# A change to a kernel

A Trainium2 kernel in Tile. Each change is traced through the code before it is run; then its result is given, and at the end why.

## The inputs

From the reference program:

~~~python
D_MODEL = 1024
BATCH = 1
SEQ = 512
DEPTH = 2
N_HEADS_A = 4
HEAD_DIM_A = 128
WIDTH_A = N_HEADS_A * HEAD_DIM_A
CONV_A = 4
CHUNK = 64
SSM_WIDTH = 512
SSM_GROUP = 16
N_GROUPS = SSM_WIDTH // SSM_GROUP
SSM_STATE = 64
D_IN_AB = 4 * WIDTH_A + 2 * N_HEADS_A + SSM_WIDTH
D_MIX_AB = WIDTH_A + SSM_WIDTH
POOL_WINDOWS = (2, 4, 8, 16)
POOL_GROUP = D_MODEL // len(POOL_WINDOWS)
MEM_LEN = 256
N_HEADS_X = 4
HEAD_DIM_X = D_MODEL // N_HEADS_X
D_FF = 2816
CONV_FFN = 3
RMS_EPS = 1e-6
N_EVEN = (DEPTH + 1) // 2
N_ODD = DEPTH // 2
kernel_name = "hybrid_deltanet_s5_pool_decoder"
~~~

The reference program's inputs, by name, type and shape:

~~~text
x: float32 [1, 512, 1024]
mem: float32 [1, 256, 1024]
norm_mix_g: float32 [2, 1024]
norm_xa_g: float32 [2, 1024]
norm_ffn_g: float32 [2, 1024]
norm_mem_g: float32 [1024]
norm_final_g: float32 [1024]
w_in_ab: float32 [1, 1024, 2568]
conv_qkv_a: float32 [1, 4, 1536]
a_log_a: float32 [1, 4]
dt_bias_a: float32 [1, 4]
onorm_g_a: float32 [1, 128]
ssm_lambda_re: float32 [1, 32, 64]
ssm_lambda_im: float32 [1, 32, 64]
ssm_b_re: float32 [1, 32, 64, 16]
ssm_b_im: float32 [1, 32, 64, 16]
ssm_c_re: float32 [1, 32, 16, 64]
ssm_c_im: float32 [1, 32, 16, 64]
ssm_d: float32 [1, 32, 16]
ssm_log_dt: float32 [1, 32]
w_glu_b: float32 [1, 512, 512]
b_glu_b: float32 [1, 512]
w_out_ab: float32 [1, 1024, 1024]
pool_w: float32 [1, 4, 256, 256]
pool_scale: float32 [1, 1024]
xa_wq: float32 [2, 1024, 1024]
xa_wkv: float32 [2, 1024, 2048]
xa_wo: float32 [2, 1024, 1024]
ffn_w_up: float32 [2, 1024, 5632]
ffn_conv: float32 [2, 3, 5632]
ffn_w_down: float32 [2, 2816, 1024]
~~~

## The kernel

This version passes the check below. Parts that the changes do not touch are left out, as marked.

~~~python
import math
from contextlib import ExitStack
from itertools import chain
import numpy as np
import concourse.bass as bass
import concourse.bacc as bacc
import concourse.tile as tile
from concourse import mybir
from concourse.bass_utils import run_bass_kernel_spmd
from concourse.masks import make_identity
F32 = mybir.dt.float32
F32R = mybir.dt.float32r
I32 = mybir.dt.int32
AF = mybir.ActivationFunctionType
ALU = mybir.AluOpType
AX = mybir.AxisListType
T = 512
D = 1024
KT = D // 128
MEM = 256
DFF = 2816
FT = DFF // 128
GROUPS = ((0, 8), (8, 16), (16, 22))
WINDOWS = (2, 4, 8, 16)
EPS = 1e-6
SMALL = {}
_c = 0
for _n, _w in (
    ("g_mix", 16), ("g_xa", 16), ("g_ffn", 16), ("g_mem", 8), ("g_final", 8),
    ("conv", 48), ("ffn_conv", 2 * 2 * FT * 3), ("pool_scale", 8),
    ("onorm", 1), ("b_glu", 4), ("ssm_d", 16), ("a_log", 4), ("dt_bias", 4),
    ("lam_re", 16), ("lam_im", 16), ("log_dt", 16),
# ... lines 33 to 35 left out
NSMALL = _c
MIX = """
k0 k3 ba rs k1 rb bt k2 kc1 kc2 su3 su0 kc0 kc3 qp3 ssk gc eg vp1 rg su1 sw0 rk dec1 dec0 kh1 sw1 vp3 kh2 st0 dec3
dec2 kh0 su2 am2 am0 am1 kh3 sc0 vt3 am3 i i i i i i vp0 st1 vp2 sc1 i sy0 i i i i i gp1 gp3 i sw2 i gp2 qp1 i i i i
vt1 qp2 qp0 gp0 i ea0 sy1 i vt2 i qk1 i st2 i i qk0 i ea1 i i i i i i i i i i ea2 ea3 i mem qk2 kt2 eb2 qk3 ya0 ya1 B
ya3 B eb3 sc2 ya2 eb1 eb0 sw3 xa0 xa3 xa2 B xa1 yb0 yb3 yb2 yb1 B kt1 xb0 vt0 kt0 B xb2 B W2 sy2 xb1 xb3 B kt3 B B U0
U2 U1 B U3 W1 W0 B cs0 W3 co0 cw1 B co1 B B cs1 B B cw2 st3 cs2 B cw3 sc3 co3 co2 B B ld so B sy3 B B rr B B yo2 B B B
B yo3 yo1 gu0 B yo0 gu1 gu2 B gu3 B B
""".split()
POOL = (5, 6, 9, 10, 12, 13, 14, 15, 20, 21, 22, 23, 24, 27, 28, 29, 36)
class Net:
    def __init__(self, tc, A, ctx):
        self.tc, self.nc, self.A = tc, tc.nc, A
        nc = self.nc
        P = lambda name, bufs, **k: ctx.enter_context(tc.tile_pool(name=name, bufs=bufs, **k))
        self.cp = P("cp", 1)
        self.wp = P("wp", 1)
        self.ap_ = P("ap", 56)
        self.sc = None
        self.tp = P("tp", 8)
        self.zp = P("zp", 4)
        self.rp = P("rp", 2)
        self.dp = P("dp", 4, space=bass.MemoryType.DRAM)
        self.n = 0
        self.units = []
        self.pool_units = ()
        self.area = None
        self.tset = "n"
        self.prepped = {}
        self.loaded = {}
        self.ui = 0
        self.small = self.cp.tile([128, NSMALL], F32, name="small")
        o, w = SMALL["g_mix"]
        nc.scalar.dma_start(self.small[:, o : o + w], A["small"][:, o : o + w])
        self.ident = self.cp.tile([128, 128], F32, name="ident")
        make_identity(nc, self.ident)
        self.ones = self.cp.tile([128, 128], F32, name="ones")
        nc.gpsimd.memset(self.ones, 1.0)
    def behind(self, ins, gate):
        self.tc.add_manual_dep(ins.ins, gate.ins.name, mybir.DependencyInfo(mybir.DependencyClass.NoSync, mybir.DependencyReason.DATA), reason="order")
    def sm(self, name, i=0, n=1):
        o, w = SMALL[name]
        return self.small[:, o + i : o + i + n]
    def nm(self, s):
        self.n += 1
        return f"{s}_{self.n}"
    def t(self, dt=F32, s="t", shape=(128, T)):
        return self.ap_.tile(list(shape), dt, tag="a", name=self.nm(s))
    def tiny(self, n, s="y", dt=F32):
        return self.tp.tile([128, n], dt, tag=f"{self.tset}{n}", name=self.nm(s))
    def dram(self, s):
        return self.dp.tile([128, 4, 128], F32, tag=s, name=self.nm(s))
    def column(self, n, s="y"):
        if self.area is None:
            return self.tiny(n, s)
        if self.cur + n > 1024:
            self.cur = 0
        self.cur += n
        return self.area[:, self.cur - n : self.cur]
    def psum(self, s="ps", shape=(128, 512)):
        return self.ps.tile(list(shape), F32, tag="ps", name=self.nm(s))
    LOOK = 2
    PAD = 8
    def _load(self, i):
        if i not in self.loaded:
            src = self.units[i]
            self.loaded[i] = self.wp.tile([128, src.shape[1]], F32, tag="raw", bufs=3, name=self.nm("raw"))
            self.nc.sync.dma_start(self.loaded[i], src)
    def _prep(self, i):
        nc = self.nc
        self._load(i)
        raw = self.loaded[i]
        n = raw.shape[1]
        H = self.wp.tile([128, n], F32R, tag="wh", bufs=4, name=self.nm("wh"))
        L = self.wp.tile([128, n], F32R, tag="wl", bufs=4, name=self.nm("wl"))
        nc.scalar.copy(H, raw)
        if i in self.pool_units:
            nc.scalar.activation(L, raw, AF.Copy, scale=-1.0)
            nc.gpsimd.dma_start(L, self.units[i], accum_op=ALU.add)
        else:
            nc.vector.tensor_tensor(L, raw, H.bitcast(F32), ALU.subtract)
        self.prepped[i] = (H, L)
    def first(self, N, src):
        nc = self.nc
        n = self.units[0].shape[1] // 2
        for i in range(2):
            self.loaded[i] = self.wp.tile([128, 2 * n], F32, tag="raw", bufs=3, name=self.nm("raw"))
            self.prepped[i] = tuple(self.wp.tile([128, 2 * n], F32R, tag=q, bufs=4, name=self.nm(q)) for q in ("wh", "wl"))
        x = [self.t(F32, "x") for _ in range(KT)]
        def part(i, p):
            nc.sync.dma_start(self.loaded[i][:, p], self.units[i][:, p])
            H, L = self.prepped[i]
            nc.scalar.copy(H[:, p], self.loaded[i][:, p])
            nc.vector.tensor_tensor(L[:, p], self.loaded[i][:, p], H[:, p].bitcast(F32), ALU.subtract)
        halves = slice(0, n), slice(n, 2 * n)
        for k in range(KT):
            nc.sync.dma_start(x[k], src[k])
            if k in (0, 2):
                part(0, halves[k // 2])
            self.norm_tile(N, x[k], square=False)
        for k in range(KT):
            if k < 2:
                part(1, halves[k])
# ... lines 139 to 141 left out
    def w(self):
        i = self.ui
        for j in range(i, min(i + 1 + self.LOOK, len(self.units))):
            if j not in self.prepped:
                self._prep(j)
        for j in range(i, min(i + 3, len(self.units))):
            self._load(j)
        self.ui += 1
        return self.prepped[i]
    def mm3(self, ps, w, x, start, stop):
        mm = self.nc.tensor.matmul
        (wh, wl), (xh, xl) = w, x
        mm(ps, wh, xh, start=start, stop=False)
        mm(ps, wh, xl, start=False, stop=False)
        mm(ps, wl, xh, start=False, stop=stop)
    def split_from(self, src, s="hl", shape=(128, T)):
        H = self.t(F32R, s + "h", shape)
        L = self.t(F32R, s + "l", shape)
        self.nc.scalar.copy(H, src)
        self.nc.vector.tensor_tensor(L, src, H.bitcast(F32), ALU.subtract)
        return H, L
    def rsqrt(self, v, n, s="rs", out=None):
        nc = self.nc
        y = out if out is not None else self.tiny(n, s)
        t, q = (self.column(n, s + c) for c in "tq")
        u, hv = (self.tiny(n, s + c) for c in "uv")
        i = nc.vector
        c = math.sqrt(0.375)
# ... lines 170 to 177 left out
        return y
    def norm_begin(self, gname, gi, n=T, quick=False):
        return dict(g=gname, gi=gi, n=n, hl=[], ks=[], acc=None, cnt=0, sq=0, quick=quick)
    def norm_tile(self, N, x, split=True, hl=None, at=None, defer=None, square=True):
        nc = self.nc
        k = N["cnt"]
        at = k if at is None else at
        N["cnt"] += 1
        n = N["n"]
        if split:
            g = self.sm(N["g"], N["gi"] * KT + at)
            H, L = hl or (self.t(F32R, "xh", (128, n)), self.t(F32R, "xl", (128, n)))
            nc.scalar.activation(H, x, AF.Copy, scale=g)
            rest = lambda: nc.vector.scalar_tensor_tensor(L, x, g, H.bitcast(F32), ALU.mult, ALU.subtract)
            if defer is None:
                N["last"] = rest()
            else:
                defer.append(rest)
            N["hl"].append((H, L))
            N["ks"].append(at)
        if square:
            self.norm_square(N, x)
    def norm_square(self, N, x):
        nc = self.nc
        k = N["sq"]
        N["sq"] += 1
        sq = self.t(F32, "sq", (128, N["n"]))
        nc.scalar.activation(sq, x, AF.Square)
        if k == 0:
            N["acc"] = sq
        else:
            eng = nc.gpsimd if k < 6 and not N["quick"] else nc.vector
            eng.tensor_tensor(N["acc"], N["acc"], sq, ALU.add)
    def norm_end(self, N, eps=EPS, div=D):
        nc = self.nc
        nt = N["n"] // 128
        ps = self.psum("ss", (128, 4, 128))
        for c in range(nt):
            nc.tensor.transpose(ps[:, c, :], N["acc"][:, c * 128 : (c + 1) * 128], self.ident)
        v = self.tiny(nt, "ms")
        nc.vector.reduce_sum(v, ps[:, :nt, :], AX.X)
        nc.vector.tensor_scalar(v, v, 1.0 / div, eps, ALU.mult, ALU.add)
        N["r"] = self.cp.tile([128, nt], F32, name=self.nm("r"))
        self.rsqrt(v, nt, out=N["r"])
        return N["r"]
    def row(self, r, cols, s="rB", sb=True):
        nc = self.nc
        ps = self.psum("row")
        for j, c in enumerate(cols):
            nc.tensor.transpose(ps[:, j * 128 : (j + 1) * 128], r[:, c : c + 1].to_broadcast([128, 128]), self.ident)
        if not sb:
            return ps
        n = 128 * len(cols)
        B = self.t(F32, s, (128, n))
        nc.scalar.copy(B, ps[:, :n])
        return B
    def sel_const(self):
        self.sel = self.cp.tile([128, 32], F32R, name="sel")
        self.nc.vector.memset(self.sel.bitcast(F32), 0.0)
        for i in range(3):
            p = slice(32 * i, 32 * i + 32)
            self.nc.scalar.copy(self.sel[p, :], self.ident[p, p])
    def rows3(self, r, n):
        nc = self.nc
        v = nc.vector
        R = self.rp.tile([128, 128], F32, tag="R3", name=self.nm("R3"))
# ... lines 244 to 250 left out
        ps = self.psum("R3")
        nc.tensor.transpose(ps[:, :128], R, self.ident)
        RT = self.rp.tile([128, 128], F32R, tag="RT", name=self.nm("RT"))
        nc.scalar.copy(RT, ps[:, :128])
        return RT
    def rowr(self, RT, cols, add=None):
        ps = self.psum("row")
        mm = self.nc.tensor.matmul
        for j, c in enumerate(cols):
            o = ps[:, j * 128 : (j + 1) * 128]
            mm(o, self.sel[:, c : c + 1].to_broadcast([128, 128]), RT, start=True, stop=add is None)
            if add is not None:
                mm(o, self.identr, add, start=False, stop=True)
        return ps
    def mem_norm(self):
        nc = self.nc
        N = self.norm_begin("g_mem", 0, MEM, True)
        for q in range(2):
            H4, L4 = (self.zp.tile([128, 4, MEM], F32R, tag="z", name=self.nm("mz")) for _ in range(2))
            mem = self.wp.tile([128, 4 * MEM], F32, tag="raw", bufs=3, name=self.nm("mem"))
            nc.sync.dma_start(mem, self.A["memT"][q])
            for k in range(4):
                self.norm_tile(N, mem[:, k * MEM : (k + 1) * MEM], hl=(H4[:, k, :], L4[:, k, :]))
        return N
    def keys(self, ks, N):
        nc = self.nc
        held = []
# ... lines 278 to 303 left out
    def values(self, vs, N):
        nc = self.nc
        r = N["r"]
        for nb in range(2):
            pss = [self.psum("vp") for _ in range(2)]
            for q in range(4):
                w = self.w()
                for kk in range(2):
                    k = 2 * q + kk
                    sl = slice(kk * 512, (kk + 1) * 512)
                    for mt in range(2):
                        ms = slice(mt * 128, (mt + 1) * 128)
                        H, L = N["hl"][k]
# ... lines 317 to 319 left out
            for mt in range(2):
                H = self.t(F32R, "vh")
                L = self.t(F32R, "vl")
# ... lines 323 to 326 left out
    def attention(self, x, N, kv, after):
        nc = self.nc
        ks, vs = kv[:2]
        r16 = self.tp.tile([128, 4], F32, tag="r16", bufs=2, name=self.nm("r16"))
        os_ = []
        qs, ptok = [], {}
        def Q(u):
            qs.append(self.split_from(self.proj_ps(N), "q"))
            if u == 0:
                r = self.norm_end(N)
                nc.vector.tensor_scalar_mul(r16, r, 1.0 / 16.0)
# ... lines 338 to 362 left out
        def PT(h):
            pT = []
            for mt in range(2):
                ps = self.psum("pT")
                for c in range(4):
                    nc.tensor.transpose(ps[:, c * 128 : (c + 1) * 128], ptok[h][c // 2][:, c % 2, mt * 128 : (mt + 1) * 128], self.ident)
                pT.append(self.split_from(ps, "pt"))
            return pT
        def PV(h, pT):
            for d in range(2):
                ps = self.psum("pv")
                col = (h * 2 + d) * 128
                nb_, off = col // 512, col % 512
                for mt in range(2):
                    v = vs[nb_ * 2 + mt]
                    self.mm3(ps, (v[0][:, off : off + 128], v[1][:, off : off + 128]), pT[mt], mt == 0, mt == 1)
                os_.append(self.split_from(ps, "o"))
# ... lines 380 to 395 left out
        for _ in pj:
            pass
    def proj_residual(self, x, hl, after, lead, stages, end=KT):
        nc = self.nc
        pss = {}
        n = stages[-1]
        def part(m, a, b):
            if m not in pss:
                pss[m] = (self.w(), self.psum("op"))
            w, ps = pss[m]
            for k in range(a, b):
                sl = slice(k * 128, (k + 1) * 128)
                self.mm3(ps, (w[0][:, sl], w[1][:, sl]), hl[k], k == 0, k == n - 1)
            if b == n:
                nc.vector.tensor_tensor(x[m], ps, x[m], ALU.add)
                if after:
                    after(m)
        a = 0
        for b in stages:
            for m in range(lead):
                part(m, a, b)
                if b < n:
                    yield
            a = b
        for m in range(lead, end):
            part(m, 0, n)
            yield
    def last_residual(self, x, hl, N, out):
# ... lines 424 to 426 left out
        half = (slice(0, h), slice(h, T))
        xg, ws, ps, last, r, rB = {}, {}, {}, {}, {}, {}
        def whole(m):
            self.norm_tile(N, x[m], split=False)
            xg[m] = self.t(F32, "xg")
            nc.scalar.activation(xg[m], x[m], AF.Copy, scale=self.sm(N["g"], m))
# ... lines 433 to 452 left out
        def stats(e):
            pss = self.psum("ss")
            for c in range(2):
                sl = slice(c * 128, (c + 1) * 128)
                nc.tensor.matmul(pss[:, c : c + 1], acc[:, half[e]][:, sl], self.ones[:, 0:1], start=True, stop=False)
                nc.tensor.matmul(pss[:, c : c + 1], last[e][:, sl], self.ones[:, 0:1], start=False, stop=True)
            ms = self.tiny(2, "ms")
            v.tensor_scalar(ms, pss[:, :2], 1.0 / D, EPS, ALU.mult, ALU.add)
            r[e] = self.rsqrt(ms, 2)
        def row(e):
            p = self.row(r[e], range(2), sb=False)[:, :h]
            q = self.t(F32, "rB", (128, h))
            nc.scalar.copy(q, p)
            rB[e] = p, q
        def store(e):
            for ms, pool, queue in ((3,), 0, nc.sync), ((4, 5), 0, nc.sync), ((0, 1), 1, nc.scalar), ((6, 7), 0, nc.sync), ((2,), 1, nc.scalar):
                o = self.t(F32, "fo", (128, len(ms), h))
                for i, m in enumerate(ms):
                    if pool:
                        nc.gpsimd.tensor_tensor(o[:, i, :], xg[m][:, half[e]], rB[e][1], ALU.mult)
                    else:
                        v.scalar_tensor_tensor(o[:, i, :], x[m][:, half[e]], self.sm(N["g"], m), rB[e][0], ALU.mult, ALU.mult)
                q = queue if e else nc.sync
                q.dma_start(out[ms[0] : ms[-1] + 1, :, half[e]].rearrange("m p t -> p m t"), o)
        for m in range(4, KT):
            down(m, 0)
        down(4, 1)
# ... lines 480 to 489 left out
    def ffn(self, l, x, N, before_last, after):
        nc = self.nc
        rB = None
        hid = []
        def up(j, half):
            return self.proj_ps(N)
        def taps(j, half, ps):
            h = self.t(F32, "h")
            nc.vector.tensor_tensor(h, ps, rB, ALU.mult)
            c0 = ((l * 2 + half) * FT + j) * 3
            cw = lambda i: self.sm("ffn_conv", c0 + i)
            a = self.t(F32, "a")
            nc.scalar.activation(a, h, AF.Copy, scale=cw(2))
            nc.vector.scalar_tensor_tensor(a[:, 1:], h[:, : T - 1], cw(1), a[:, 1:], ALU.mult, ALU.add)
            nc.vector.scalar_tensor_tensor(a[:, 2:], h[:, : T - 2], cw(0), a[:, 2:], ALU.mult, ALU.add)
            if half == 0:
                nc.scalar.activation(a, a, AF.Silu)
            return a
        def join(g, v):
            nc.vector.tensor_tensor(g, g, v, ALU.mult)
            hid.append(self.split_from(g, "f"))
        for gi, (j0, j1) in enumerate(GROUPS):
            hid.clear()
            for j in range(j0, j1):
                p0 = up(j, 0)
                if rB is None:
# ... lines 516 to 518 left out
                    g = taps(j, 0, p0)
                else:
                    g = taps(j, 0, p0)
                    p1 = up(j, 1)
                v = taps(j, 1, p1)
                join(g, v)
            n = j1 - j0
            if gi == 2 and before_last:
                before_last()
            if l == 1 and gi == 2:
                self.last_residual(x, list(hid), *after)
                return
            for _ in self.proj_residual(x, list(hid), after if gi == 2 else None, 2, (n - 1, n)):
                pass
    def pool_mixer(self, x, N, bg, after):
        nc = self.nc
        ws = [self.w(), self.w()]
        for t in self.wb:
            nc.gpsimd.memset(t[:, :, : self.PAD], 0.0)
        def mm(m):
            gi, e = m // 2, m % 2
            w = ws[gi // 2]
            ps = self.psum("pl")
            for kk in range(2):
                o = (gi % 2) * 512 + kk * 256 + e * 128
                self.mm3(ps, (w[0][:, o : o + 128], w[1][:, o : o + 128]), N["hl"][gi * 2 + kk], kk == 0, kk == 1)
            return ps
        pss = {}
        order = (4, 5, 6, 7, 2, 3, 0, 1)
        for i, m in enumerate(order):
            if i == 4:
                r = self.norm_end(N)
            pss[m] = mm(m)
            if i >= 4:
                z = self.t(F32, "plz")
                nc.scalar.copy(z, pss[m])
                pss[m] = z
        rB = self.row(r, range(4))
        v = nc.vector
        defer = []
        for gi in (2, 3, 1, 0):
            win = WINDOWS[gi]
            at = lambda t, sh: t[:, :, self.PAD - sh : self.PAD - sh + T]
            z, ping, pong = self.wb
            for e in range(2):
                v.tensor_tensor(at(z, 0)[:, e, :], pss[2 * gi + e], rB, ALU.mult)
            cur, sh = z, 1
            while sh < win:
                v.tensor_tensor(at(ping, 0), at(cur, 0), at(cur, sh), ALU.add)
                cur, ping, pong = ping, pong, ping
                sh *= 2
            cur = at(cur, 0)
            v.tensor_tensor(cur[:, :, : win - 1], cur[:, :, : win - 1], self.cnt[:, gi : gi + 1, : win - 1].to_broadcast([128, 2, win - 1]), ALU.mult)
            for f in defer:
                f()
            defer = []
            v.scalar_tensor_tensor(cur, cur, 1.0 / win, at(z, 0), ALU.mult, ALU.subtract)
            for e in range(2):
                m = 2 * gi + e
                v.scalar_tensor_tensor(x[m], cur[:, e, :], self.sm("pool_scale", m), x[m], ALU.mult, ALU.add)
                after(m, defer)
            self.run(bg, 3)
        for f in defer:
            f()
    def run(self, bg, n=None):
        while n is None or n > 0:
            if next(bg, bg) is bg:
                return
            if n is not None:
                n -= 1
    def pool_consts(self):
        nc = self.nc
        self.cnt = self.cp.tile([128, 4, 16], F32, name="cnt")
        nc.gpsimd.memset(self.cnt, 1.0)
        for gi, win in enumerate(WINDOWS):
            for t in range(win - 1):
                nc.gpsimd.memset(self.cnt[:, gi, t : t + 1], float(win) / (t + 1))
    def exp_tiny(self, x, n, em1=False, gate=None):
        nc = self.nc
        v = nc.vector
        xc, r = (self.tiny(n, s) for s in ("ex", "er"))
        k, p = (self.column(n, s) for s in ("ek", "ep"))
        i = v.tensor_scalar(xc, x, -87.0, 87.0, ALU.max, ALU.min)
        if gate is not None:
            self.behind(i, gate)
        v.tensor_scalar(k, xc, 1.4426950408889634, 12582912.0, ALU.mult, ALU.add)
        v.tensor_scalar(k, k, 12582912.0, None, ALU.subtract)
        v.scalar_tensor_tensor(r, k, -0.693359375, xc, ALU.mult, ALU.add)
        v.scalar_tensor_tensor(r, k, 2.12194440e-4, r, ALU.mult, ALU.add)
# ... lines 608 to 610 left out
        v.tensor_scalar(xc.bitcast(I32), k, 127.0, 8388608.0, ALU.add, ALU.mult)
        o = self.tiny(n, "eo")
        if em1:
            v.tensor_mul(o, p, xc)
            v.scalar_tensor_tensor(o, xc, -1.0, o, ALU.add, ALU.add)
        else:
            v.scalar_tensor_tensor(o, p, 1.0, xc, ALU.add, ALU.mult)
        return o
    def log1p_tiny(self, e, n):
        v = self.nc.vector
        s, z = (self.tiny(n, q) for q in ("ls", "lz"))
        p = self.column(n, "lp")
        v.tensor_scalar(s, e, 2.0, None, ALU.add)
# ... lines 624 to 632 left out
    def dn_consts(self):
        nc = self.nc
        self.triu = self.cp.tile([128, 128], F32, name="triu")
        nc.gpsimd.memset(self.triu, 1.0)
        nc.gpsimd.affine_select(self.triu, self.triu, pattern=[[1, 128]], base=0, channel_multiplier=-1, compare_op=ALU.is_ge, fill=0.0)
        self.neg = self.cp.tile([128, 128], F32R, name="neg")
        self.identr = self.cp.tile([128, 128], F32R, name="identr")
        nc.scalar.activation(self.neg, self.triu, AF.Copy, bias=-8192.0, scale=8192.0)
        nc.scalar.copy(self.identr, self.ident)
    def proj_ps(self, N):
        w = self.w()
        ps = self.psum("in")
        for i, k in enumerate(N["ks"]):
            sl = slice(k * 128, (k + 1) * 128)
            self.mm3(ps, (w[0][:, sl], w[1][:, sl]), N["hl"][i], i == 0, i == KT - 1)
        return ps
    def scaled(self, ps, rB):
        self.nc.vector.tensor_tensor(ps, ps, rB, ALU.mult)
        return ps
    def conv_silu(self, h, ci):
        nc = self.nc
        a = self.t(F32, "cv")
        cw = lambda i: self.sm("conv", ci * 4 + i)
        nc.scalar.activation(a, h, AF.Copy, scale=cw(3))
        for sh in (1, 2, 3):
            nc.vector.scalar_tensor_tensor(a[:, sh:], h[:, : T - sh], cw(3 - sh), a[:, sh:], ALU.mult, ALU.add)
        nc.scalar.activation(a, a, AF.Silu)
        return a
    def square(self, x):
        sq = self.t(F32, "sq")
        self.nc.scalar.activation(sq, x, AF.Square)
        return sq
    def sumsq(self, squares):
        ps = self.psum("tr")
        for h, sq in enumerate(squares):
            for c in range(4):
                self.nc.tensor.matmul(ps[:, h * 4 + c : h * 4 + c + 1], sq[:, c * 128 : (c + 1) * 128], self.ones[:, 0:1], start=True, stop=True)
        return ps[:, : 4 * len(squares)]
    def mixer0(self, N, kv_out, x):
        nc = self.nc
        v = nc.vector
        CS = [slice(c * 128, (c + 1) * 128) for c in range(4)]
        b3 = lambda t: t.rearrange("p (c s) -> p c s", c=4)
        per = lambda: [None] * 4
        mp = lambda n, s: self.mp.tile([128, n], F32, name=s)
        wba = self.mp.tile([128, KT, 8], F32, name="wba")
        nc.sync.dma_start(wba, self.A["wba"].rearrange("p (k c) -> p k c", c=8))
        wb = self.zp.tile([128, KT, 128], F32R, tag="z", name="wb")
# ... lines 681 to 683 left out
        Zin = self.zp.tile([128, 32, 32], F32, tag="z", name=self.nm("Zin"))
# ... lines 685 to 690 left out
        D = {}
# ... lines 692 to 696 left out
        def k(h):
            kps[h] = self.proj_ps(N)
        def kc(h):
            kT[h] = self.conv_silu(self.scaled(kps[h], D["rB"]), 4 + h)
            sqk[h] = self.square(kT[h])
        def rs():
            D["r"] = self.norm_end(N)
            self.ssm_params(N["last"])
        def rb():
            D["rB"] = self.row(D["r"], range(4))
        def ba_():
            psb = self.psum("ba")
            for k in range(KT):
                for i in range(2):
                    nc.tensor.matmul(psb, wb[:, k, :], N["hl"][k][i], start=k + i == 0, stop=k == KT - 1 and i == 1)
            D["bf"] = self.t(F32, "bf")
            nc.scalar.copy(D["bf"], psb)
# ... lines 714 to 738 left out
        def vp(h):
            vT[h] = self.conv_silu(self.scaled(self.proj_ps(N), D["rB"]), 8 + h)
        def gp(h):
            gs[h] = self.t(F32, "gt")
            nc.scalar.activation(gs[h], self.scaled(self.proj_ps(N), D["rB"]), AF.Silu)
        def qp(h):
            qT[h] = self.conv_silu(self.scaled(self.proj_ps(N), D["rB"]), h)
            sqq[h] = self.square(qT[h])
        def ssk():
            va = self.tiny(16, "ssk")
            v.tensor_scalar(va, self.sumsq(sqk), EPS, None, ALU.add)
            self.rsqrt(va, 16, out=rkG[:, 0:16])
        def gc():
            psg = self.psum("G")
            nc.tensor.matmul(psg[:, 0:16], self.triu, g, start=True, stop=True)
            nc.tensor.matmul(psg[:, 16:32], self.ones, g, start=True, stop=True)
            v.tensor_copy(G3[:, 0:16], psg[:, 0:16])
            v.tensor_copy(G3[:, 32:48], psg[:, 16:32])
            v.tensor_tensor(G3[:, 16:32], G3[:, 32:48], G3[:, 0:16], ALU.subtract)
            v.tensor_copy(Gb[:, 0:16], G)
            v.tensor_copy(Gb[:, 16:32], beta)
        def rg():
            D["RG"] = self.rows3(Gb, 32)
        def eg():
            v.tensor_copy(eG3, self.exp_tiny(G3, 48))
            v.tensor_copy(rkG[:, 16:32], eG)
            v.tensor_copy(sKb, eG3[:, 16:32])
            v.tensor_mul(sK, beta, eG)
        def rk():
            D["Rk"] = self.rows3(rkG, 32)
        def dec(h):
            ps = self.rowr(D["RG"], range(4 * h, 4 * h + 4), self.neg)
            d = decT[h] = self.t(F32, "dec")
            for c in range(4):
                nc.scalar.activation(d[:, CS[c]], ps[:, CS[c]], AF.Relu, bias=G[:, 4 * h + c : 4 * h + c + 1], scale=-1.0)
            nc.scalar.activation(d, d, AF.Exp, scale=-1.0)
        def khat(h):
            ps = self.rowr(D["Rk"], range(4 * h, 4 * h + 4))
            v.tensor_tensor(kT[h], kT[h], ps, ALU.mult)
            ps = self.rowr(D["RG"], range(16 + 4 * h, 20 + 4 * h))
            Kb[h] = self.t(F32, "kb")
            v.tensor_tensor(Kb[h], kT[h], ps, ALU.mult)
        def amat(h):
            ps = self.psum("At")
            for c in range(4):
                nc.tensor.matmul(ps[:, CS[c]], kT[h][:, CS[c]], Kb[h][:, CS[c]], start=True, stop=True)
            a = At[h] = self.t(F32, "At")
            v.tensor_tensor(a, ps, decT[h], ALU.mult)
            for b in range(4):
                o = Zin[32 * b : 32 * b + 32, :, 4 * h : 4 * h + 4]
                i = b3(a)[32 * b : 32 * b + 32, :, 32 * b : 32 * b + 32]
                nc.scalar.copy(o.rearrange("p t c -> p c t"), i)
        def vtr(h):
            ps = self.psum("vt")
            for c in range(4):
                nc.tensor.transpose(ps[:, CS[c]], vT[h][:, CS[c]], self.ident)
            for c in range(4):
                hc = 4 * h + c
                nc.scalar.activation(vT[h][:, CS[c]], ps[:, CS[c]], AF.Copy, scale=beta[:, hc : hc + 1])
        def ktok(h):
            ps = self.psum("kt")
            for c in range(4):
                nc.tensor.transpose(ps[:, CS[c]], kT[h][:, CS[c]], self.ident)
            x1, x2 = Kbg[h], Kbar[h] = self.t(F32, "kbg"), self.t(F32, "kbar")
            for c in range(4):
                hc = 4 * h + c
                v.tensor_scalar_mul(x1[:, CS[c]], ps[:, CS[c]], sK[:, hc : hc + 1])
                nc.scalar.activation(x2[:, CS[c]], ps[:, CS[c]], AF.Copy, scale=sKb[:, hc : hc + 1])
        def qk(h):
            ps = self.psum("qk")
            for c in range(4):
                nc.tensor.matmul(ps[:, CS[c]], kT[h][:, CS[c]], qT[h][:, CS[c]], start=True, stop=True)
            a = decT[h]
            v.tensor_tensor(a, ps, a, ALU.mult)
            QK[h] = a
            sq = ssq[:, 4 * h : 4 * h + 4]
            v.tensor_scalar(sq, self.sumsq([sqq[h]]), EPS, None, ALU.add)
            ps = self.rowr(D["Rk"], range(16 + 4 * h, 20 + 4 * h))
            v.tensor_tensor(qT[h], qT[h], ps, ALU.mult)
        def invert():
            self.area = None
            X = self.px.tile([128, 32, 32], F32, tag="px", name=self.nm("X"))
            v.memset(X, 0.0)
            v.memset(X.rearrange("p t s -> p (t s)")[:, ::33], 1.0)
            Zt = self.zp.tile([128, 32, 32], F32, tag="z", name=self.nm("Zt"))
            v.transpose(Zt.rearrange("p t s -> p (t s)"), Zin.rearrange("p t m -> p (t m)"))
            tmp = self.zp.tile([128, 1024], F32, tag="z", name=self.nm("Xt"))
# ... lines 826 to 831 left out
            XT = tmp.rearrange("p (s t) -> p s t", s=32)
# ... lines 833 to 848 left out
        def i():
            if "inv" not in D:
                assert None not in At
                D["inv"] = invert()
            next(D["inv"])
        def block(h, lev):
            E = self.t(F32, "E")
            nc.gpsimd.memset(E, 0.0)
            w = 32 << lev
            for b in range(0, 128, 2 * w):
                p, q = slice(b, b + w), slice(b + w, b + 2 * w)
                nc.scalar.copy(b3(E)[p, :, q], b3(At[h])[p, :, q])
            return E
        def e0(h):
            assert D["inv"]
            E0[h] = block(h, 0)
        def e1(h):
            assert E0[h] is not None
            D["E1", h] = block(h, 1)
        def ystage(h, E):
            assert Xl[h] is not None
            ps = self.psum("Y")
            for c in range(4):
                nc.tensor.matmul(ps[:, CS[c]], E[:, CS[c]], Xl[h][:, CS[c]], start=True, stop=True)
            Y = self.t(F32, "Y")
            nc.scalar.copy(Y, ps)
            return Y
        def xstage(h, Y, both):
            p2 = self.psum("Xu")
            for c in range(4):
                nc.tensor.matmul(p2[:, CS[c]], Y[:, CS[c]], Xu[h][:, CS[c]], start=True, stop=True)
            if both:
                p1 = self.psum("Xl")
                for c in range(4):
                    nc.tensor.matmul(p1[:, CS[c]], Xu[h][:, CS[c]], Y[:, CS[c]], start=True, stop=True)
                v.tensor_tensor(Xl[h], Xl[h], p1, ALU.subtract)
            v.tensor_tensor(Xu[h], Xu[h], p2, ALU.subtract)
        def y0(h):
            Y0[h] = ystage(h, E0[h])
        def x0(h):
            xstage(h, Y0[h], True)
            D["x0", h] = True
        def y1(h):
            assert D["x0", h]
            Y1[h] = ystage(h, D["E1", h])
        def x1(h):
            xstage(h, Y1[h], False)
            D["x1", h] = True
        def uw(lst, h, a, b, s):
            assert D["x1", h]
            ps = self.psum(s)
            for c in range(4):
                nc.tensor.matmul(ps[:, CS[c]], a[:, CS[c]], b[:, CS[c]], start=True, stop=True)
            lst[h] = self.t(F32, s)
            nc.scalar.copy(lst[h], ps)
        def cw(c):
            pw = self.psum("wS")
            S = D["S", c - 1]
            for h in range(4):
                nc.tensor.matmul(pw[:, CS[h]], WT[h][:, CS[c]], S[:, CS[h]], start=True, stop=True)
            vn = self.t(F32, "vn")
            for h in range(4):
                v.tensor_tensor(vn[:, CS[h]], U[h][:, CS[c]], pw[:, CS[h]], ALU.subtract)
            D["vn", c] = [vn[:, CS[h]] for h in range(4)]
        def vns(c):
            return D["vn", c] if c else [U[h][:, CS[0]] for h in range(4)]
        def cs(c):
            pS = self.psum("S")
            for h in range(4):
                nc.tensor.matmul(pS[:, CS[h]], Kbar[h][:, CS[c]], vns(c)[h], start=True, stop=True)
            Sn = self.t(F32, "S")
            if c == 0:
                v.tensor_copy(Sn, pS)
            else:
                for h in range(4):
                    hc = 4 * h + c
                    v.scalar_tensor_tensor(Sn[:, CS[h]], D["S", c - 1][:, CS[h]], eGL[:, hc : hc + 1], pS[:, CS[h]], ALU.mult, ALU.add)
            D["S", c] = Sn
        def co(c):
            po = self.psum("o")
            for h in range(4):
                if c:
                    nc.tensor.matmul(po[:, CS[h]], D["S", c - 1][:, CS[h]], qT[h][:, CS[c]], start=True, stop=False)
                nc.tensor.matmul(po[:, CS[h]], vns(c)[h], QK[h][:, CS[c]], start=c == 0, stop=True)
            for h in range(4):
                if c == 0:
                    oT[h] = self.t(F32, "oT")
                nc.scalar.copy(oT[h][:, CS[c]], po[:, CS[h]])
            D["o", c] = True
        def so():
            assert all(D["o", c] for c in range(4))
            sso = self.sumsq([self.square(o) for o in oT])
            c_ = self.rsqrt(ssq, 16)
            v.tensor_scalar_mul(c_, c_, 128.0 ** -0.5)
            m2 = self.tiny(16, "m2")
            v.tensor_mul(m2, c_, c_)
            v.tensor_tensor(m2, m2, sso, ALU.mult)
            v.tensor_scalar(m2, m2, 1.0 / 128, EPS, ALU.mult, ALU.add)
            self.rsqrt(m2, 16, out=ro)
            v.tensor_mul(ro, ro, c_)
            D["ro"] = ro
        def rr():
            D["Ro"] = self.rows3(D["ro"], 16)
        def yo(h):
            ps = self.rowr(D["Ro"], range(4 * h, 4 * h + 4))
            a = self.t(F32, "ya")
            v.scalar_tensor_tensor(a, oT[h], self.sm("onorm"), gs[h], ALU.mult, ALU.mult)
            v.tensor_tensor(a, a, ps, ALU.mult)
            hl[h] = self.split_from(a, "mx")
        def sw_(j):
            sw[j] = self.ssm_weights(j)
        def su(j):
            us[j] = self.ssm_u(N, j, D["rB"])
        def sc(j):
            self.ssm_scan(j, us[j], sw[j])
        def sy(j):
            ys[j] = self.ssm_out(j, us[j], sw[j])
            gl[j] = self.split_from(ys[j], "gl", (128, 128, 4))
# ... lines 967 to 980 left out
        def mem():
            assert None not in Xl
            mem = self.mem_norm()
            kv_out.extend([[], [], mem])
            D["bg"] = chain(self.keys(kv_out[0], mem), self.values(kv_out[1], mem))
        def ld():
            for k in range(KT):
                x.append(self.t(F32, "x"))
                nc.sync.dma_start(x[k], self.A["xT"][k])
# ... lines 990 to 999 left out
    def ssm_params(self, gate):
# ... lines 1001 to 1007 left out
        kv = self.cp.tile([128, 4], F32, name="kvec")
# ... lines 1009 to 1048 left out
        self.lp = lp = self.mp.tile([128, 3, 16, 5], F32, name="lp")
# ... lines 1050 to 1054 left out
        self.m4 = self.mp.tile([128, 16], F32, name="m4")
        v.tensor_scalar(self.m4, one(em1, 3), 1.0, None, ALU.add)
        rot = self.mp.tile([128, 2, 16], F32, name="rot")
        v.tensor_copy(rot[:, 0, :], one(c1, 3))
        v.tensor_copy(rot[:, 1, :], one(s, 3))
        nr, t1, t2 = y("nr"), y("t1"), y("t2")
# ... lines 1061 to 1080 left out
        self.bs = self.mp.tile([128, 2, 16, 4], F32, name="bs")
# ... lines 1082 to 1085 left out
        r16 = self.mp.tile([128, 2, 16], F32, name="r16s")
        q15 = lambda i: self.rQ[:, i, :, 15:16].rearrange("p j o -> p (j o)")
        g = nc.gpsimd
        ta, tb = (self.mp.tile([128, 16], F32, name=q) for q in ("r16a", "r16b"))
# ... lines 1090 to 1096 left out
        self.dd = self.mp.tile([32, 16, 32], F32, name="dd")
        sh = [32, 16, 32]
# ... lines 1099 to 1101 left out
    def rot_powers(self, r, n, s):
        g = self.nc.gpsimd
        T_ = self.mp.tile([128, 2, 16, n], F32, name=s)
        tmp = self.mp.tile([128, 2, 16, n // 2], F32, name=s + "t")
# ... lines 1106 to 1109 left out
        while m < n:
            for o, cnt, base, mul in ((m, 1, m // 2, m // 2), (m + 1, m - 1, 1, m)):
                sh = [128, 16, cnt]
                A_, B_ = (T_[:, q, :, mul : mul + 1].to_broadcast(sh) for q in range(2))
# ... lines 1114 to 1124 left out
    def ssm_weights(self, ut):
# ... lines 1126 to 1135 left out
        def combo(out, a, sa, b, sb, sub):
            t, u = (v4(self.t(F32, "sw", (128, 256)), 16) for _ in range(2))
            g.tensor_tensor(t, a, sa, ALU.mult)
            g.tensor_tensor(u, b, sb, ALU.mult)
            for (o, x), (_, y) in zip(halves(t, out), halves(u, out)):
                g.tensor_tensor(o, x, y, ALU.subtract if sub else ALU.add)
        br, bi = Sc(self.bs[:, 0, js, :]), Sc(self.bs[:, 1, js, :])
        wr, wi = self.t(F32, "wbr"), self.t(F32, "wbi")
        cre = self.pp.tile([128, 4, 5, 32], F32, tag="cre", bufs=2, name=self.nm("cre"))
        cim = self.pp.tile([128, 4, 5, 32], F32, tag="cim", bufs=2, name=self.nm("cim"))
# ... lines 1146 to 1159 left out
        S8 = [128, 4, 8, 16]
        Pa = lambda q: self.rP[:, q, js, :].rearrange("p j (a o) -> p j a o", o=1).to_broadcast(S8)
        Qb = lambda q: self.rQ[:, q, js, :].rearrange("p j (o b) -> p j o b", o=1).to_broadcast(S8)
        tt = self.t(F32, "tt", (128, 4, 8, 16))
        g.tensor_tensor(ct, Pa(0), Qb(0), ALU.mult)
        g.tensor_tensor(tt, Pa(1), Qb(1), ALU.mult)
        g.tensor_tensor(ct, ct, tt, ALU.subtract)
        t2 = self.t(F32, "tt", (128, 4, 8, 16))
        g.tensor_tensor(st, Pa(0), Qb(1), ALU.mult)
        g.tensor_tensor(t2, Pa(1), Qb(0), ALU.mult)
        g.tensor_tensor(st, st, t2, ALU.add)
        ct, st = (t.rearrange("p j a b -> p j (a b)") for t in (ct, st))
        return dict(ut=ut, wr=wr, wi=wi, cre=cre, cim=cim, ct=ct, st=st)
    def ssm_stationary(self, W):
        nc = self.nc
# ... lines 1175 to 1177 left out
        for src in (wr, wi):
# ... lines 1179 to 1181 left out
            o = self.t(F32, "w1")
            nc.scalar.copy(o, ps)
            w1.append(o)
        ps = self.psum("w3")
        for j in range(4):
            for q, (b, c) in enumerate(((wr, cre), (wi, cim))):
                nc.tensor.matmul(ps[:32, j * 128 : j * 128 + 128], b[:, j * 128 + 96 : j * 128 + 128], c[:, j, 0:4, :], start=q == 0, stop=False)
            nc.tensor.matmul(ps[:32, j * 128 : j * 128 + 32], self.ident[:32, :32], self.dd[:, W["ut"] * 4 + j, :], start=False, stop=True)
        w3 = self.t(F32, "w3", (128, 4, 128))
        g.memset(w3, 0.0)
        p3 = ps.rearrange("p (j c) -> p j c", j=4)
        for tau in range(4):
            r = slice(tau * 32, tau * 32 + 32)
            nc.scalar.copy(w3[r, :, tau * 32 :], p3[:32, :, : 128 - tau * 32])
        W.update(w1=w1, w3=w3)
    def ssm_u(self, N, ut, rB):
        nc = self.nc
        ps = self.proj_ps(N)
        A = self.t(F32, "sp", (128, 4, 128))
        q4 = lambda t: t.rearrange("p (n q) -> p q n", q=4)
        nc.vector.tensor_tensor(A, q4(ps), q4(rB), ALU.mult)
        d = self.dram("du")
        nc.scalar.dma_start(d, A)
        U = self.t(F32, "su", (128, 4, 128))
        for tau in range(4):
            nc.scalar.dma_start(U[tau * 32 : tau * 32 + 32], d[:, tau, :].rearrange("(j c) n -> c j n", j=4))
        return U
    def ssm_scan(self, ut, U, W):
# ... lines 1210 to 1212 left out
        f = lambda t: t.rearrange("p j n -> p (j n)")
        pv = []
        for q in range(2):
            ps = self.psum("V", (128, 4, 128))
            for j in range(4):
                nc.tensor.matmul(ps[:, j, :], W["w1"][q][:, j * 128 : j * 128 + 128], U[:, j, :], start=True, stop=True)
            pv.append(ps)
        S3 = (128, 4, 128)
        zr, zi, t0, t1 = (self.t(F32, "sz", S3) for _ in range(4))
        v.tensor_tensor(zr, pv[0], ct, ALU.mult)
        v.tensor_tensor(t0, pv[1], st, ALU.mult)
        v.tensor_tensor(zi, pv[1], ct, ALU.mult)
        v.tensor_tensor(t1, pv[0], st, ALU.mult)
        g.tensor_tensor(zr, zr, t0, ALU.add)
        g.tensor_tensor(zi, zi, t1, ALU.subtract)
        for j in range(4):
            m4 = self.m4[:, ut * 4 + j : ut * 4 + j + 1].to_broadcast([128, 128])
            v.tensor_tensor_scan(t0[:, j, :], m4, zr[:, j, :], 0.0, ALU.mult, ALU.add)
            v.tensor_tensor_scan(t1[:, j, :], m4, zi[:, j, :], 0.0, ALU.mult, ALU.add)
        xr, xi = zr, zi
        xr, xi = self.t(F32, "sx", S3), self.t(F32, "sx", S3)
        a, b = self.t(F32, "sa", S3), self.t(F32, "sb", S3)
        L = lambda t: t[:, :, 0:127]
        R = lambda t: t[:, :, 1:128]
        g.memset(xr[:, :, 0:1], 0.0)
        g.memset(xi[:, :, 0:1], 0.0)
        v.tensor_tensor(R(xr), L(t0), L(ct), ALU.mult)
        g.tensor_tensor(R(a), L(t1), L(st), ALU.mult)
        v.tensor_tensor(R(xi), L(t1), L(ct), ALU.mult)
        g.tensor_tensor(R(b), L(t0), L(st), ALU.mult)
        v.tensor_tensor(R(xr), R(xr), R(a), ALU.subtract)
        v.tensor_tensor(R(xi), R(xi), R(b), ALU.add)
        W.update(xr=xr, xi=xi)
    def ssm_out(self, ut, U, W):
        nc = self.nc
        v = nc.vector
        S3 = (128, 4, 128)
        xr, xi = W["xr"], W["xi"]
        py = self.psum("sy", S3)
        for j in range(4):
            nc.tensor.matmul(py[:, j, :], W["cre"][:, j, 1:5, :], xr[:, j, :], start=True, stop=False)
            nc.tensor.matmul(py[:, j, :], W["cim"][:, j, 1:5, :], xi[:, j, :], start=False, stop=False)
            nc.tensor.matmul(py[:, j, :], W["w3"][:, j, :], U[:, j, :], start=False, stop=True)
        y = self.t(F32, "sg", S3)
        nc.scalar.activation(y, py, AF.Gelu_apprx_tanh)
        d = self.dram("dy")
# ... lines 1259 to 1263 left out
def trunk(tc, A, out, ctx):
# ... lines 1265 to 1267 left out
    U = n.units
# ... lines 1269 to 1271 left out
    for s in MIX:
        f = s.rstrip("0123456789")
        if f in mix:
            w, o = mix[f]
            U.append(A[w][o + int(s[len(f) :])])
        elif f == "gu" and s in ("gu0", "gu2"):
            U.append(A["wglu"][int(s[2:]) // 2])
        elif f == "B":
            if b % 2 == 0:
                U.append(A["wk0"][b // 2] if b < 16 else A["wv0"][b // 2 - 8])
            b += 1
    assert b == 32
    for l in range(2):
        if l == 1:
            n.pool_units += tuple(len(U) + i for i in range(2, 19, 2))
            U += [A["pool"][i] for i in (0, 1)]
            U += [A["wv1"][i] for i in range(8)] + [A["wk1"][i] for i in range(3, 8)]
        else:
            U += [A["wout"][i] for i in range(8)]
        U += [A[f"wq{l}"][i] for i in range(8)] + [A[f"wo{l}"][i] for i in range(8)]
        for gi, (j0, j1) in enumerate(GROUPS):
            U += [A[f"up{l}"][i] for i in range(2 * j0, 2 * j1)]
            if l == 0 and gi == 2:
                U += [A["wk1"][i] for i in range(3)]
            U += [A[f"dn{l}_{gi}"][i] for i in range(8)]
    n.sel_const()
    n.dn_consts()
    n.pool_consts()
    psum = dict(space=bass.MemoryType.PSUM)
    with tc.tile_pool(name="mp", bufs=1) as n.mp, tc.tile_pool(name="mix", bufs=1) as n.pp, tc.tile_pool(name="ps", bufs=6, **psum) as n.ps, tc.tile_pool(name="px", bufs=1, **psum) as n.px:
        N = n.norm_begin("g_mix", 0, quick=True)
        E = mybir.EngineType
        n.area, n.cur = n.px.tile([128, 1024], F32, tag="px", name="area"), 0
        with tc.manual_schedule(engines={E.PE, E.SP, E.Activation, E.DVE}):
            n.first(N, A["xT"])
        kv = []
        x = []
        hl = n.mixer0(N, kv, x)
        N = n.norm_begin("g_xa", 0)
        for _ in n.proj_residual(x, hl, lambda m: n.norm_tile(N, x[m]), 3, (4, 6, 7, 8)):
            pass
    with tc.tile_pool(name="win", bufs=1) as wpool, tc.tile_pool(name="ps8", bufs=8, **psum) as n.ps:
        for l in range(2):
            if l == 1:
                N = n.norm_begin("g_xa", 1)
                bg = chain(n.values(kv[1], kv[2]), kv[3])
                n.wb = [wpool.tile([128, 2, n.PAD + T], F32, name=n.nm("wb")) for _ in range(3)]
                n.pool_mixer(x, Nn, bg, lambda m, q: n.norm_tile(N, x[m], at=m, defer=q))
                n.run(bg)
            Nf = n.norm_begin("g_ffn", l)
            n.attention(x, N, kv, lambda m: n.norm_tile(Nf, x[m]))
            Nn = n.norm_begin("g_final", 0) if l else n.norm_begin("g_mix", 1)
            def next_keys():
                kv[:2] = [], []
                kv.append(n.keys(kv[0], kv[2]))
                n.run(kv[3], 6)
            n.ffn(l, x, Nf, None if l else next_keys, (Nn, out) if l else lambda m: n.norm_tile(Nn, x[m]))
def blocks(w):
    K, M = w.shape
    a = w.reshape(K // 128, 128, M // 128, 128).transpose(2, 1, 0, 3)
    return np.ascontiguousarray(a.reshape(M // 128, 128, K))
def cols(v):
    return v.reshape(-1, 128).T
def arrange(inp):
    f = {k: np.asarray(v) for k, v in inp.items()}
    A = {}
    A["xT"] = np.ascontiguousarray(f["x"][0].T.reshape(KT, 128, T))
    A["memT"] = np.ascontiguousarray(f["mem"][0].T.reshape(2, 4, 128, MEM).transpose(0, 2, 1, 3).reshape(2, 128, 4 * MEM))
    small = np.zeros((128, NSMALL), np.float32)
    def put(name, a):
        o, w = SMALL[name]
        small[:, o : o + w] = a.reshape(128, w)
# ... lines 1344 to 1346 left out
    put("ffn_conv", f["ffn_conv"].transpose(0, 2, 1).reshape(2 * 2 * FT, 128, 3).transpose(1, 0, 2))
    put("pool_scale", cols(f["pool_scale"][0]))
    put("onorm", f["onorm_g_a"][0].reshape(128, 1))
    put("b_glu", cols(f["b_glu_b"][0]))
    put("ssm_d", np.tile(f["ssm_d"][0].reshape(16, 32).T, (4, 1)))
# ... lines 1352 to 1365 left out
    A["w_in"] = blocks(perm)
    A["wba"] = np.ascontiguousarray(wi[:, 2048:2056].reshape(KT, 128, 8).transpose(1, 0, 2).reshape(128, KT * 8))
    for l in range(2):
        A[f"wq{l}"] = blocks(f["xa_wq"][l])
# ... lines 1370 to 1374 left out
        A[f"up{l}"] = np.ascontiguousarray(up.reshape(2 * FT, 128, D))
        for gi, (j0, j1) in enumerate(GROUPS):
            A[f"dn{l}_{gi}"] = blocks(f["ffn_w_down"][l][j0 * 128 : j1 * 128])
    pw = f["pool_w"][0].reshape(2, 2, 2, 128, 256).transpose(0, 3, 1, 2, 4)
    A["pool"] = np.ascontiguousarray(pw.reshape(2, 128, 1024))
    return A
def kernel(**inputs):
    arrays = arrange(inputs)
    nc = bacc.Bacc("TRN2", target_bir_lowering=False, num_devices=1)
    A = {k: nc.dram_tensor(f"in_{k}", a.shape, mybir.dt.from_np(a.dtype), kind="ExternalInput").ap() for k, a in arrays.items()}
    out = nc.dram_tensor("out_0", (KT, 128, T), F32, kind="ExternalOutput").ap()
    with tile.TileContext(nc, schedule_with_timeline_sim=True) as tc, ExitStack() as ctx:
        trunk(tc, A, out, ctx)
    r = run_bass_kernel_spmd(nc, [{f"in_{k}": a for k, a in arrays.items()}], core_ids=[0])
    y = r.results[0]["out_0"].reshape(D, T)
    return np.ascontiguousarray(y.T)[None]
~~~

## The check

Each version is built for the chip and then run in the instruction-level simulator with its race detector on. The run must end, and the outputs must be finite and agree with the reference within bounds. A version can fail by a data race, a semaphore race, a deadlock, NaN or inf, wrong values, a read of memory that it has not written, or a refusal by the build. The simulator fills memory that was never written with NaN and refuses most reads of bytes that still belong to an earlier tile. Tile gives a tile its slot at its first write; tiles of one tag take their slots in the order in which the code first writes them, while other ready work may be reordered; a deadlock over slots is found when the kernel is built.

## Change 1, to the kernel above

~~~diff
--- before.py
+++ after.py
@@ -50,7 +50,7 @@
         P = lambda name, bufs, **k: ctx.enter_context(tc.tile_pool(name=name, bufs=bufs, **k))
         self.cp = P("cp", 1)
         self.wp = P("wp", 1)
-        self.ap_ = P("ap", 56)
+        self.ap_ = P("ap", 48)
         self.sc = None
         self.tp = P("tp", 8)
         self.zp = P("zp", 4)
~~~

### Trace

1. The diff has one hunk. `self.ap_ = P("ap", 56)` becomes `P("ap", 48)`. Every `self.t(...)` tile carries `tag="a"` in this pool, with a slot of 512 fp32, or 2048 bytes per partition. SBUF use falls by 16 KiB. No index, operand, PSUM bank or semaphore is edited.

2. Space: 48 × 2048 is 98304 bytes against 114688 before, so nothing can overflow. Does a smaller pool permit a stale read? Tile makes a new tenant of a slot wait for every accessor of the previous one, so fewer slots add waits, not races. The remaining question is whether those waits can always be met.

3. First trips: `first` gives 16 H/L tiles for `N["hl"]`, 8 `x` tiles and squares, about 26 in all. `proj_ps` reads the 16 until the last projection, which is `gp0` in MIX. No shortage arises here.

4. Count along MIX, live tiles after each piece: `bt` 17; `kc1 kc2` 21; `su3 su0` 23; `kc0 kc3` 27; `qp3` 29; `ssk` frees four `sqk`, 25; `vp1` 26; `su1` 27; `sw0` (`wr`, `wi`) 29; `dec1 dec0` 31; `kh1` 32; `sw1` 34; `vp3` 35; `kh2` 36; `st0` 37; `dec3 dec2` 39; `kh0` 40; `su2` 41; three `am` 41, each trading `Kb` for `At`; `kh3` 42. The allocation lines of `ct`, `st` are left out, so they count as zero here.

5. `sc0`: `w1` is released after the V matmuls, giving 40. `zr zi t0 t1` make 44; after the scans `zr zi` leave, and `xr xi a` bring 45. `b` can take `t1`'s place, because `R(xi)` is the last reader of `t1`. This fits.

6. `am3` 42, `vp0` 43, `st1` 44, `vp2` 45. `sc1`: 43 without `w1`, then `t0 t1 xr xi a` reach 48, and `b` again replaces `t1`. This just fits and ends at 45.

7. `sy0` frees `U0`, `w3`, `xr`, `xi` and leaves two `gl` tiles: 43, not counting `ys[0]`, whose allocation is left out. `gp1 gp3` make 45. Apart from `ys[0]`, these are hl 16, rB 1, kT 4, U 3, qT3 and sqq3 2, vT 4, dec 4, At 4, w3/xr/xi of tile 1, 3, gl 2, gs 2.

8. `sw2`: `combo` takes two "sw" tiles while `wr`, `wi` live, so at least 45 + 4 = 49 once both are written. Going on in code order: `wr wi` 47, `gp2` 48, `qp1` 50 (`qT`, `sqq`), `qp2` 52, `qp0` 54, `gp0` 55. This suits 56 slots and exceeds 48.

9. Is that already a cycle? `hl` needs the matmuls of `gp2 qp1 qp2 qp0 gp0`, which write PSUM, not tag "a". The pool `ps` has 6 banks, and `vt1` writes in place. Ready PE work may run ahead, fill five banks and release the 16 `hl` slots. Step 8 is therefore a shortage that a reordering can relieve, not a proven cycle.

10. After `gp0` there is little to run ahead. Before `mem`, without `ys[0]` and `ys[1]`: kT 4, U 2, qT 4, sqq 2, vT 4, QK 4, At 4, gl 4, gs 4, w1/w3 3, E0 4, which is 39. `Xl` and `Xu`, four each, are allocated in lines left out; if they carry tag "a" the total is 47. `mem` adds `acc` and a square, 49, relieved by `qk2 qk3` freeing `sqq`.

11. Then `kt2` adds `kbg`, `kbar`, `eb2` and `eb3` add E tiles, and the B steps after `sc2` add key tiles. `sc2` needs five more at its peak while giving back two. With `xa0 xa1 xa3` run ahead to free their Y, a rough count is still about 49, with `Xl` and `Xu` under tag "a". Tiles later in the code, `ya2` and `eb1`, cannot take slots before those of `sc2`, so the work that would free At and E0 stands behind the blocked write. That closes a cycle.

12. Other phases: attention holds x 8, hl 16, values 8, keys and q; its query projections can wait in 8 banks. The FFN stays near 43 to 47. Neither is clearly worse than the mixer.

13. Weighing: no stale read, race or value change follows from the hunk. The live set reaches 55 in code order against 48 slots. Run-ahead of PE work relieves the first shortage, while the stretch from `mem` to `sc2` offers little relief, though it rests partly on unseen allocations. The forecast is a slot deadlock found when the kernel is built.

Verdict before the run: it deadlocks (chance of passing: 20 in 100).

### Result

The version deadlocked.

~~~text
DeadlockException: Deadlock detected!
Tile sx_419_2365 (needed by I-2369, InstMemset from kernel.py::1238) is waiting for a slot of tag 'a' of pool 'ap' (bufs=48); all of that tag's slots are held by At_229_1335, At_231_1346, E_390_2237, E_411_2333, X_360_2101, X_361_2107, X_362_2113, X_363_2119, X_364_2125, X_365_2131, X_368_2145, X_369_2151, Y_397_2270, ct_306_1741, cv_101_693, cv_119_792, cv_121_801, cv_127_841, cv_141_943, cv_202_1183, cv_255_1476, cv_266_1548, cv_319_1819, cv_326_1876, cv_332_1917, dec_175_1069, dec_177_1084, dec_213_1244, dec_215_1259, glh_281_1618, glh_344_1988, gll_282_1619, gll_345_1989, gt_283_1632, gt_2 [cut]
If the tiles on a line above must be live at the same time, raise bufs= for their tag or give some of them another tag.
  line 1386, in kernel: with tile.TileContext(nc, schedule_with_timeline_sim=True) as tc, ExitStack() as ctx:
~~~

## Why change 1 failed

Another version passed the same check. Against the failing version (the hunks that bear on the fault; 7 others are left out):

~~~diff
--- before.py
+++ after.py
@@ -50,7 +50,7 @@
         P = lambda name, bufs, **k: ctx.enter_context(tc.tile_pool(name=name, bufs=bufs, **k))
         self.cp = P("cp", 1)
         self.wp = P("wp", 1)
-        self.ap_ = P("ap", 48)
+        self.ap_ = P("ap", 56)
         self.sc = None
         self.tp = P("tp", 8)
         self.zp = P("zp", 4)
~~~

The message names the write: `g.memset(xi[:, :, 0:1], 0.0)` in `ssm_scan` (counting from the marks of left-out lines puts the reported line 1238 on `xi`). By MIX position it is likely `sc2`. Every `self.t(...)` tile shares tag `a`, and the only edit was `P("ap", 56)` to `P("ap", 48)`.

The printed holders number 35 before the list is cut: 2 `At`, 2 `E`, 8 `X`, 1 `Y`, 1 `ct`, 11 `cv`, 4 `dec`, 4 `glh`/`gll` and 2 `gt`, the last name truncated. The other 13 are not shown. The two `At` tiles are likely those that `eb1` and `eb0` still read. Those steps stand after `sc2` in MIX, and each must first write its own `E` in tag `a`. The `cv`, `dec` and `gt` tiles likewise wait for later steps that write into tag `a`, and the `glh`/`gll` tiles, whose reader is left out, likely do too. By the stated rule, tiles of a tag are first written in code order, so no later write may take a slot ahead of `xi`, and no holder that waits for such a write, directly or behind `xa2` in PE's written order (`manual_schedule`), is released.

The hunk restoring 56 removes the shortage, as in the passing kernel; it supplies the slots rather than silencing a check. The build stops during ordering, so nothing reaches a chip.

The trace in hindsight. Step 11 decided it: `sc2`'s tiles block `ya2` and `eb1`, whose work would free older tiles. The message confirms the place. Two of its details do not hold. It lets `xa1` run ahead to free its Y, yet `Y_397_2270` is held, by its number likely the Y of `ya1`. It also keeps E0 behind the blocked write, yet only two `E` names are held, by their numbers likely those of `eb2` and `eb3`: `ya2`'s matmuls read E0 and write PSUM, so they could run ahead.

Step 4, "so they count as zero here", is false: `ct_306_1741` holds a slot of tag `a`. `st`, whose allocation is left out, is likely the same. Step 6, "This just fits", is then false: 48 becomes at least 49. Step 5, "This fits", is doubtful: with the `ct` of tiles 0 and 1 its 45 becomes 47, and with `st` 49. Step 10's 39 likewise becomes 40 with `ct` and 41 with `st`, and its later totals rise with it. Step 8, "This suits 56 slots", is doubtful: 55 becomes 56 with `ct`, 57 with `st`. So a code-order peak above `bufs` does not by itself prove a deadlock.

Steps 10 and 11 rested on left-out allocations; eight `X` names settle that doubt. Key tiles remain unseen. Step 9's relief of the first shortage is borne out: the stop came later, so by the order of first writes `gp0` had already got its slot. Step 12's other phases: not run.

To carry over. When `bufs` of a widely shared tag is cut, count the live tiles at each first write, including those a helper returns in a dict, and ask whether any holder can be released without a later first write in that same tag.
